# A change to a kernel

A Trainium2 kernel in Tile. Each change is traced through the code before it is run; then its result is given, and at the end why.

## The inputs

From the reference program:

~~~python
D_MODEL = 1024
BATCH = 1
SEQ = 256
DEPTH = 2
CHUNK = 64
Q_BLOCK = 128
N_A_LAYERS = DEPTH // 2
N_B_LAYERS = DEPTH - N_A_LAYERS
D_FF = 2816
D_RNN = D_MODEL
N_LRU_BLOCKS = 8
LRU_BLOCK = D_RNN // N_LRU_BLOCKS
CONV_WIDTH = 4
LRU_C = 8.0
N_HEADS = 8
HEAD_DIM = D_MODEL // (2 * N_HEADS)
ROPE_THETA = 10000.0
EPS = 1e-6
SUBLN_EPS = 1e-5
kernel_name = "hybrid_rglru_diffattn_yoco_macaron"
~~~

The reference program's inputs, by name, type and shape:

~~~text
x: float32 [1, 256, 1024]
ffn1_norm: float32 [2, 1024]
ffn1_w_gate: float32 [2, 1024, 2816]
ffn1_w_up: float32 [2, 1024, 2816]
ffn1_w_down: float32 [2, 2816, 1024]
ffn2_norm: float32 [2, 1024]
ffn2_w_gate: float32 [2, 1024, 2816]
ffn2_w_up: float32 [2, 1024, 2816]
ffn2_w_down: float32 [2, 2816, 1024]
mix_norm: float32 [2, 1024]
rec_w_in: float32 [1, 1024, 2048]
rec_conv_w: float32 [1, 4, 1024]
rec_conv_b: float32 [1, 1024]
rec_w_a: float32 [1, 8, 128, 128]
rec_b_a: float32 [1, 1024]
rec_w_x: float32 [1, 8, 128, 128]
rec_b_x: float32 [1, 1024]
rec_lambda: float32 [1, 1024]
rec_w_out: float32 [1, 1024, 1024]
kv_norm: float32 [1024]
w_k: float32 [1024, 1024]
w_v: float32 [1024, 1024]
k_norm: float32 [64]
lambda_k1: float32 [64]
lambda_k2: float32 [64]
attn_w_q: float32 [1, 1024, 1024]
q_norm: float32 [1, 64]
lambda_q1: float32 [1, 64]
lambda_q2: float32 [1, 64]
sub_norm: float32 [1, 128]
attn_w_o: float32 [1, 1024, 1024]
~~~

## The kernel

This version passes the check below.

~~~python
import math
from contextlib import ExitStack
import numpy as np
import concourse.bass as bass
import concourse.bacc as bacc
import concourse.tile as tile
from concourse import mybir
from concourse.bass_utils import run_bass_kernel_spmd
from concourse._compat import with_exitstack
F32 = mybir.dt.float32
F32R = mybir.dt.float32r
BF16 = mybir.dt.bfloat16
AF = mybir.ActivationFunctionType
ALU = mybir.AluOpType
AX = mybir.AxisListType
P = 128
D = 1024
KD = 8
T = 256
NT = 2
FF = 2816
NF = 22
NH = 8
HD = 64
EPS = 1e-6
SUBLN_EPS = 1e-5
FG = 2
REC_STEPS = (
    "W R0s W R1s R2s R3s R4m L0a L1a R5s R6m W L2s L3s R7s G0m D0 L4m L5m L6m L7a G1s E0 E1 G2m E2 "
    "G3s M0 E3 D1 H4a M1 M2 E4 M3 H6m O0 M4 E5 M5 W W O1 E6 M6 E7 O2 O3 M7"
).split()
ATT_STEPS = (
    "Q0mm K0ss K1mm S0mm S1mm Q1ss V0mm A0 S2ms S3ms A2 V1sm S4mm S5mm O0 A4 O1 O2 A6 O3 O4 O5"
).split()
REC_OUT = "0m 1m 23m 45m 67s"
ATT_OUT = "0m 1m 23m 45m 67s"
TABLE = {AF.Silu: "silu", AF.Sigmoid: "sigmoid", AF.Exp: "exp", AF.Tanh: "exp", AF.Sqrt: "sqrt",
         AF.Gelu_apprx_tanh: "gelu"}
LAMBDA_INIT = 0.8 - 0.6 * math.exp(-0.3 * 1)
V_F1 = (0, 8)
V_F2 = (16, 24)
V_MIX = (32, 40)
V_KV = 48
V_CW = 56
V_CB = 88
V_BA = 96
V_BX = 104
V_SUB = 112
V_LAM = 113
NV = 121
R_COS = 384
R_SIN = 512
NR = 640
RW = 2048
GW = 1024
RB = 3
GB = 6
DA = 1
SA = 2
DM = (8, 8, 8, 7)
MB = 4
SB = 2
AB = 2
B_GU = NF * KD * 2
B_DN = NF * KD
B_FFN = B_GU + B_DN
O_FFN0 = 0
O_AX = O_FFN0 + B_FFN
O_REC = O_AX + 16
O_FFN1 = O_REC + 192
O_FFN2 = O_FFN1 + B_FFN
O_QKV = O_FFN2 + B_FFN
O_FFN3 = O_QKV + 256
NBLK = O_FFN3 + B_FFN
NRAW = NBLK // 16
O_FFN = (O_FFN0, O_FFN1, O_FFN2, O_FFN3)
def offsets(steps, o):
    at = {}
    for step in steps:
        size = {"R": KD, "G": KD, "P": 2 * KD, "H": 2 * KD, "O": KD, "Q": 4 * KD, "K": 4 * KD, "V": 4 * KD}.get(step[0], 0)
        if size:
            at[step[:2]] = o
            o += size
    at["end"] = o
    return at
@with_exitstack
def trunk(ctx: ExitStack, tc, xT, wts, vec, rows, eye, out):
    nc = tc.nc
    const = ctx.enter_context(tc.tile_pool(name="const", bufs=1))
    act = ctx.enter_context(tc.tile_pool(name="act", bufs=1))
    wk = ctx.enter_context(tc.tile_pool(name="wk", bufs=2))
    raws = ctx.enter_context(tc.tile_pool(name="raws", bufs=RB))
    wsp = ctx.enter_context(tc.tile_pool(name="wsp", bufs=GB))
    psm = ctx.enter_context(tc.tile_pool(name="psm", bufs=MB, space=bass.MemoryType.PSUM))
    psa = ctx.enter_context(tc.tile_pool(name="psa", bufs=AB, space=bass.MemoryType.PSUM))
    xa = const.tile([P, KD + KD * T], F32, name="xa")
    x = [xa[:, KD + k * T:KD + (k + 1) * T] for k in range(KD)]
    vt = const.tile([P, NV], F32, name="vt")
    rw = const.tile([P, NR], F32, name="rw")
    ident = const.tile([P, P], F32, name="ident")
    ones = const.tile([P, P], F32, name="ones")
    mhalf = const.tile([P, 16], F32, name="mhalf")
    ebase = const.tile([P, 8], F32, name="ebase")
    granules = {}
    raw_tiles = {}
    load = {}
    def fetch(r):
        raw_tiles[r] = raw = raws.tile([P, RW], F32, name="raw")
        if r < 2:
            for q in range(2):
                h = q * GW + GW // 2
                first = r == 0 and q == 0
                if first:
                    nc.sync.dma_start(out=raw[:, 0:h], in_=wts[r][:, 0:h])
                c = slice(KD * (not first) + (4 * r + 2 * q) * T, KD + (4 * r + 2 * q + 2) * T)
                nc.sync.dma_start(out=xa[:, c], in_=xT[:, c])
                c = slice(h if first else q * GW, (q + 1) * GW)
                nc.sync.dma_start(out=raw[:, c], in_=wts[r][:, c])
        else:
            load["last"] = nc.sync.dma_start(out=raw, in_=wts[r])
    def split(g, run=lambda fn, **kw: fn(**kw)):
        r, gidx = g // 2, g % 2
        if r not in raw_tiles:
            fetch(r)
        raw = raw_tiles[r]
        if r == O_AX // 16:
            if gidx == 0:
                load["ax"] = act.tile([P, 2, RW], F32R, name="xk")
            hi = load["ax"][:, 0, gidx * GW:(gidx + 1) * GW]
            lo = load["ax"][:, 1, gidx * GW:(gidx + 1) * GW]
        else:
            hi = wsp.tile([P, GW], F32R, name="whi")
            lo = wsp.tile([P, GW], F32R, name="wlo")
        n = 2 if g == 0 else 1
        w = GW // n
        for q in range(n):
            a = raw[:, gidx * GW + q * w:gidx * GW + (q + 1) * w]
            c = slice(q * w, (q + 1) * w)
            run(nc.scalar.copy, out=hi[:, c], in_=a)
            nc.vector.tensor_tensor(out=lo[:, c], in0=a, in1=hi[:, c].bitcast(F32), op=ALU.subtract)
        granules[g] = (hi, lo)
    def wblk(b, n=1):
        for r in range(b // 16, min(b // 16 + 1 + DA, NRAW)):
            if r not in raw_tiles:
                fetch(r)
        for g in range(b // 8, min(b // 8 + 1 + SA, 2 * NRAW, 2 * (b // 16 + 1 + DA))):
            if g not in granules:
                split(g)
        hi, lo = granules[b // 8]
        c = slice((b % 8) * P, (b % 8 + n) * P)
        return hi[:, c], lo[:, c]
    def mm2(ps, b, xs, start, stop):
        wh, wl = wblk(b)
        nc.tensor.matmul(out=ps, lhsT=wh, rhs=xs, start=start, stop=False)
        nc.tensor.matmul(out=ps[:, 0, :], lhsT=wl, rhs=xs[:, 0, :], start=False, stop=stop)
    def mm3(ps, b, xs, start, stop):
        wh, wl = wblk(b)
        nc.tensor.matmul(out=ps, lhsT=wh, rhs=xs[:, 0, :], start=start, stop=False)
        nc.tensor.matmul(out=ps, lhsT=wh, rhs=xs[:, 1, :], start=False, stop=False)
        return nc.tensor.matmul(out=ps, lhsT=wl, rhs=xs[:, 0, :], start=False, stop=stop)
    def tail(ps, scale=1.0):
        b = w1()
        nc.scalar.activation(b, ps[:, 1, :], AF.Copy, scale=scale)
        return b
    def head_plus_tail(dst, ps):
        b = tail(ps)
        nc.vector.tensor_tensor(out=dst, in0=ps[:, 0, :], in1=b, op=ALU.add)
    def bank(shape, tag="m"):
        if tag == "a":
            return psa.tile(shape, F32, name="aux")
        if tag == "s":
            return psm.tile(shape, F32, name="sc", bufs=SB)
        return psm.tile(shape, F32, name="mm")
    def split_scaled(dst, src, gain):
        nc.scalar.activation(dst[:, 0, :], src, AF.Copy, scale=gain)
        nc.vector.scalar_tensor_tensor(out=dst[:, 1, :], in0=src, scalar=gain, in1=dst[:, 0, :].bitcast(F32),
                                       op0=ALU.mult, op1=ALU.subtract)
    def split_plain(dst, src):
        nc.scalar.copy(out=dst[:, 0, :], in_=src)
        nc.vector.tensor_tensor(out=dst[:, 1, :], in0=src, in1=dst[:, 0, :].bitcast(F32), op=ALU.subtract)
    last = {}
    def follow(fn, *args, **kw):
        if "act" in last:
            with tc.issue_after(last["act"].ins):
                last["act"] = fn(*args, **kw)
        else:
            last["act"] = fn(*args, **kw)
    def lut(out, in_, func, **kw):
        name = TABLE[func]
        if last.get("table") != name:
            last["table"] = name
            follow(nc.scalar.preload_act_table, func)
        follow(nc.scalar.activation, out, in_, func, **kw)
    acc_state = {}
    def sumsq(k, pool=False):
        if k == 0:
            acc = wk.tile([P, T], F32, name="acc", bufs=1)
            acc_state["t"] = acc
            nc.scalar.activation(acc, x[0], AF.Square)
        else:
            sq = w1()
            nc.scalar.activation(sq, x[k], AF.Square)
            eng = nc.gpsimd if pool else nc.vector
            eng.tensor_tensor(out=acc_state["t"], in0=acc_state["t"], in1=sq, op=ALU.add)
    def rstd(name, bcast=True):
        acc = acc_state["t"]
        ps = psa.tile([P, 512], F32, name="aux")
        for t in range(NT):
            nc.tensor.matmul(out=ps[:, t:t + 1], lhsT=acc[:, t * P:(t + 1) * P], rhs=ones[:, 0:1],
                             start=True, stop=True)
        v = wk.tile([P, NT], F32, name="rv")
        nc.vector.tensor_scalar(v, ps[:, 0:NT], 1.0 / D, EPS, op0=ALU.mult, op1=ALU.add)
        rt = const.tile([P, NT], F32, name=f"rt_{name}")
        nc.gpsimd.tensor_tensor(out=rt, in0=v, in1=mhalf[:, 0:NT], op=ALU.pow)
        if not bcast:
            return rt, None
        diag = w1()
        for t in range(NT):
            nc.vector.tensor_scalar(diag[:, t * P:(t + 1) * P], ident, rt[:, t:t + 1], None, op0=ALU.mult)
        pb = psa.tile([P, 512], F32, name="aux")
        nc.tensor.matmul(out=pb[:, 0:T], lhsT=ones, rhs=diag, start=True, stop=True)
        rb = wk.tile([P, T], F32, name="rb")
        nc.scalar.copy(out=rb, in_=pb[:, 0:T])
        return rt, rb
    def new_xs(pre="xs"):
        if pre == "xk":
            t = act.tile([P, KD, 2, T], F32R, name="xk")
            return [t[:, k] for k in range(KD)]
        return [act.tile([P, 2, T], F32R, name=f"{pre}{k}") for k in range(KD)]
    def slot(i, shape, dt):
        return act.tile(shape, dt, name=f"b{i}")
    def w1(shape=(P, T), dt=F32):
        return wk.tile(list(shape), dt, name="w1", bufs=10)
    def w2(shape, dt=F32):
        return wk.tile(list(shape), dt, name="w2", bufs=6)
    xs = new_xs()
    nc.vector.memset(ones, 1.0)
    nc.gpsimd.memset(mhalf, -0.5)
    nc.gpsimd.memset(ebase, math.e)
    follow(nc.scalar.preload_act_table, AF.Silu)
    last["table"] = "silu"
    warm = ones.bitcast(BF16)
    pw = psa.tile([P, 2 * P], F32, name="aux")
    for i in range(18):
        nc.tensor.matmul(out=pw, lhsT=warm[:, 0:P], rhs=warm, start=True, stop=True)
    wblk(0)
    wblk(16)
    nc.sync.dma_start(out=ident, in_=eye)
    nc.sync.dma_start(out=vt[:, 0:V_LAM], in_=vec[:, 0:V_LAM])
    for k in range(KD):
        split_scaled(xs[k], x[k], xa[:, k:k + 1])
    for k in range(KD):
        sumsq(k)
    def ffn(i, xs, rb_fn, after, hook=None):
        rb = None
        hs = []
        o = O_FFN[i]
        pair = {}
        def finish(f, ps):
            t12 = w2([P, 2, T])
            for j in range(2):
                head_plus_tail(t12[:, j, :], ps[j])
            nc.vector.tensor_tensor(out=t12, in0=t12, in1=rb.unsqueeze(1).broadcast_to([P, 2, T]), op=ALU.mult)
            s = w1()
            lut(s, t12[:, 0, :], AF.Silu)
            h = w1()
            nc.vector.tensor_tensor(out=h, in0=s, in1=t12[:, 1, :], op=ALU.mult)
            if f % 2 == 0:
                pair["t"] = slot(f // 2, [P, 2, 2, T], F32R)
            split_plain(pair["t"][:, f % 2], h)
            hs.append(pair["t"][:, f % 2])
        pss = {}
        for f in range(NF):
            pss[f] = ps = [bank([P, 2, T], "mms"[f % 3]) for _ in range(2)]
            if f < FG:
                if f == FG - 1:
                    for k in range(KD):
                        for ff in range(FG):
                            for j in range(2):
                                mm2(pss[ff][j], o + k * 2 * FG + ff * 2 + j, xs[k], k == 0, k == KD - 1)
            else:
                for k in range(KD):
                    for j in range(2):
                        mm2(ps[j], o + f * 16 + k * 2 + j, xs[k], k == 0, k == KD - 1)
            if f < FG - 1:
                continue
            if f == FG - 1:
                _, rb = rb_fn()
                for ff in range(FG):
                    finish(ff, pss.pop(ff))
            else:
                finish(f, pss.pop(f))
            if hook and f == 5:
                hook()
        o += B_GU
        for d in range(KD):
            if d < DM[i]:
                ps = psm.tile([P, 2, T], F32, name="mm")
                for f in range(NF):
                    mm2(ps, o + d * NF + f, hs[f], f == 0, f == NF - 1)
                b = tail(ps, 0.5)
                nc.vector.scalar_tensor_tensor(out=x[d], in0=ps[:, 0, :], scalar=0.5, in1=x[d],
                                               op0=ALU.mult, op1=ALU.add)
                nc.vector.tensor_tensor(out=x[d], in0=x[d], in1=b, op=ALU.add)
            else:
                ps = psm.tile([P, T], F32, name="mm")
                for f in range(NF):
                    mm3(ps, o + d * NF + f, hs[f], f == 0, f == NF - 1)
                nc.vector.scalar_tensor_tensor(out=x[d], in0=ps, scalar=0.5, in1=x[d], op0=ALU.mult, op1=ALU.add)
            after(d)
            if i == 0 and d == 4:
                wblk(O_AX)
    def out_proj(at, ins, plan):
        groups = [[int(d) for d in g[:-1]] for g in plan.split()]
        n = sum(step[0] == "O" for step in at)
        ps = {}
        def first(k):
            if not ps:
                for g, p in zip(groups, plan.split()):
                    t = bank([P, len(g), T], p[-1])
                    for q, d in enumerate(g):
                        ps[d] = t[:, q, :]
            for d in range(KD):
                mm3(ps[d], at["O%d" % k] + d, ins[k], k == 0 and any(d == g[0] for g in groups), False)
        def second(after):
            for g in groups:
                for d in g:
                    for k in range(n, KD):
                        mm3(ps[d], at["end"] + d * (KD - n) + k - n, ins[k], False, k == KD - 1 and d == g[-1])
                for d in g:
                    nc.vector.tensor_tensor(out=x[d], in0=ps[d], in1=x[d], op=ALU.add)
                    after(d)
        return first, second
    def prep(xs_new, voff, pool=False):
        def f(d):
            split_scaled(xs_new[d], x[d], vt[:, voff + d:voff + d + 1])
            sumsq(d, pool)
        return f
    sp = const.tile([P, KD], F32, name="sp")
    nsp8 = const.tile([P, KD], F32, name="nsp8")
    sp4 = const.tile([P, KD], F32, name="sp4")
    lamt = const.tile([P, 1], F32, name="lamt")
    nlam = const.tile([P, 1], F32, name="nlam")
    gcos = [const.tile([P, NT, HD], F32, name=f"gc{qi}") for qi in range(2)]
    gsin = [const.tile([P, NT, HD], F32, name=f"gs{qi}") for qi in range(2)]
    rt_ = rw[:, 0:6 * HD].rearrange("p (a d) -> p a d", d=HD)
    def small():
        with tc.issue_after(load["last"].ins):
            nc.sync.dma_start(out=vt[:, V_LAM:NV], in_=vec[:, V_LAM:NV])
            nc.sync.dma_start(out=rw, in_=rows)
        s1 = wk.tile([P, KD], F32, name="s1")
        s2 = wk.tile([P, KD], F32, name="s2")
        s3 = wk.tile([P, KD], F32, name="s3")
        lamv = vt[:, V_LAM:V_LAM + KD]
        nc.vector.tensor_scalar(s1, lamv, -1.0, None, op0=ALU.mult)
        nc.vector.tensor_tensor(out=s2, in0=s1, in1=lamv, op=ALU.min)
        nc.gpsimd.tensor_tensor(out=s3, in0=ebase, in1=s2, op=ALU.pow)
        nc.vector.tensor_scalar(s2, s3, 2.0, None, op0=ALU.add)
        nc.vector.reciprocal(s2, s2)
        nc.vector.tensor_tensor(out=s3, in0=s3, in1=s2, op=ALU.mult)
        nc.vector.tensor_tensor(out=s2, in0=s3, in1=s3, op=ALU.mult)
        nc.vector.tensor_scalar(sp, s2, 1.0 / 17.0, 1.0 / 15.0, op0=ALU.mult, op1=ALU.add)
        for n in (13, 11, 9, 7, 5, 3, 1):
            nc.vector.tensor_tensor(out=sp, in0=sp, in1=s2, op=ALU.mult)
            nc.vector.tensor_scalar(sp, sp, 1.0 / n, None, op0=ALU.add)
        nc.vector.scalar_tensor_tensor(out=sp, in0=sp, scalar=2.0, in1=s3, op0=ALU.mult, op1=ALU.mult)
        nc.vector.scalar_tensor_tensor(out=sp, in0=s1, scalar=0.0, in1=sp, op0=ALU.max, op1=ALU.add)
        nc.vector.tensor_scalar(nsp8, sp, -8.0, None, op0=ALU.mult)
        nc.vector.tensor_scalar(sp4, sp, 4.0, None, op0=ALU.mult)
        lp = wk.tile([P, 2, HD], F32, name="lp")
        nc.vector.tensor_tensor(out=lp, in0=rt_[:, 2:4, :], in1=rt_[:, 4:6, :], op=ALU.mult)
        ls = wk.tile([P, 2], F32, name="ls")
        nc.vector.reduce_sum(ls, lp, axis=AX.X)
        nc.gpsimd.tensor_tensor(out=ls, in0=ebase[:, 0:2], in1=ls, op=ALU.pow)
        nc.vector.tensor_tensor(out=lamt, in0=ls[:, 0:1], in1=ls[:, 1:2], op=ALU.subtract)
        nc.vector.tensor_scalar(nlam, lamt, -1.0, -LAMBDA_INIT, op0=ALU.mult, op1=ALU.add)
        for qi in range(2):
            gc, gs = gcos[qi], gsin[qi]
            for t in range(NT):
                cs = rw[:, R_COS + t * HD:R_COS + (t + 1) * HD]
                sn = rw[:, R_SIN + t * HD:R_SIN + (t + 1) * HD]
                nc.gpsimd.tensor_tensor(out=gc[:, t, :], in0=cs, in1=rt_[:, qi, :], op=ALU.mult)
                nc.gpsimd.tensor_tensor(out=gs[:, t, 0:32], in0=sn[:, 0:32], in1=rt_[:, qi, 32:64], op=ALU.mult)
                nc.gpsimd.tensor_tensor(out=gs[:, t, 32:64], in0=sn[:, 32:64], in1=rt_[:, qi, 0:32], op=ALU.mult)
                if qi == 0:
                    nc.gpsimd.tensor_scalar(gc[:, t, :], gc[:, t, :], HD ** -0.5, None, op0=ALU.mult)
                    nc.gpsimd.tensor_scalar(gs[:, t, :], gs[:, t, :], HD ** -0.5, None, op0=ALU.mult)
    xs_mix = new_xs()
    ffn(0, xs, lambda: rstd("f10"), prep(xs_mix, V_MIX[0]), small)
    def recurrent(xs, rb_fn, after):
        rb = None
        pend = {}
        zr = [slot(4 + g, [P, 4, T], F32) for g in range(2)]
        ix = [slot(6 + g, [P, 4, T], F32) for g in range(2)]
        rbuf = [act.tile([P, 2, 3 + T], F32, name=f"rbuf{i}") for i in range(2)]
        for i in range(2):
            nc.vector.memset(rbuf[i][:, :, 0:3], 0.0)
        def proj(b, tag, n, dst):
            nonlocal rb
            ps = bank([P, n, T], tag)
            for q in range(n):
                for k in range(KD):
                    last["pe"] = mm3(ps[:, q, :], b + q * KD + k, xs[k], k == 0 and q == 0,
                                     k == KD - 1 and q == n - 1)
            if rb is None:
                _, rb = rb_fn()
            nc.vector.tensor_tensor(out=dst, in0=ps, in1=rb.unsqueeze(1).broadcast_to([P, n, T]), op=ALU.mult)
        def conv(j, b, tag, n):
            rp = rbuf[j // n % 2]
            proj(b, tag, n, rp[:, 0:n, 3:3 + T])
            for q in range(n):
                taps(j + q, rp[:, q, :])
        def taps(j, rp):
            xcj = w1()
            for q in range(4):
                w = vt[:, V_CW + q * KD + j:V_CW + q * KD + j + 1]
                if q == 0:
                    nc.scalar.activation(xcj, rp[:, 0:T], AF.Identity, scale=w, bias=vt[:, V_CB + j:V_CB + j + 1])
                else:
                    nc.vector.scalar_tensor_tensor(out=xcj, in0=rp[:, q:q + T], scalar=w, in1=xcj,
                                                   op0=ALU.mult, op1=ALU.add)
            xcs = w2([P, 2, T], F32R)
            split_plain(xcs, xcj)
            pend[j] = (xcj, xcs)
        def lru(j, tag):
            g, jj = j // 4, j % 4
            xcj, xcs = pend.pop(j)
            pg = bank([P, 2, T], tag)
            with tc.issue_after(last["pe"].ins):
                for u in range(2):
                    mm3(pg[:, u, :], O_AX + u * KD + j, xcs, u == 0, u == 1)
            lut(zr[g][:, jj, :], pg[:, 0, :], AF.Sigmoid, bias=vt[:, V_BA + j:V_BA + j + 1])
            i = w1()
            lut(i, pg[:, 1, :], AF.Sigmoid, bias=vt[:, V_BX + j:V_BX + j + 1])
            nc.vector.tensor_tensor(out=ix[g][:, jj, :], in0=i, in1=xcj, op=ALU.mult)
        def decay(g):
            av = slot(8 + g, [P, 4, T], F32)
            for q in range(4):
                j = 4 * g + q
                z = zr[g][:, q, :]
                lut(av[:, q, :], z, AF.Exp, scale=nsp8[:, j:j + 1])
                lut(z, z, AF.Tanh, scale=sp4[:, j:j + 1])
                nc.vector.scalar_tensor_tensor(out=ix[g][:, q, :], in0=av[:, q, :], scalar=1.0, in1=ix[g][:, q, :],
                                               op0=ALU.add, op1=ALU.mult)
            lut(zr[g], zr[g], AF.Sqrt)
            for q in range(4):
                h = ix[g][:, q, :]
                nc.vector.tensor_tensor(out=h, in0=h, in1=zr[g][:, q, :], op=ALU.mult)
                nc.vector.tensor_tensor_scan(h, av[:, q, :], h, 0.0, op0=ALU.mult, op1=ALU.add)
        gs = []
        pair = {}
        def gate(j, b, tag, n):
            proj(b, tag, n, gel[j // 4][:, j % 4:j % 4 + n, :])
        def gelu(j):
            t = gel[j // 4][:, j % 4, :]
            lut(t, t, AF.Gelu_apprx_tanh)
        def merge(j):
            h = ix[j // 4][:, j % 4, :]
            nc.vector.tensor_tensor(out=h, in0=h, in1=gel[j // 4][:, j % 4, :], op=ALU.mult)
            if j % 2 == 0:
                pair["t"] = slot(j // 2, [P, 2, 2, T], F32R)
            hi, lo = pair["t"][:, j % 2, 0, :], pair["t"][:, j % 2, 1, :]
            nc.vector.tensor_copy(hi, h)
            nc.vector.tensor_tensor(out=lo, in0=h, in1=hi.bitcast(F32), op=ALU.subtract)
            gs.append(pair["t"][:, j % 2])
        gel = [slot(10, [P, 4, T], F32), slot(11, [P, 4, T], F32)]
        at = offsets(REC_STEPS, O_REC)
        first, second = out_proj(at, gs, REC_OUT)
        for step in REC_STEPS:
            kind = step[0]
            if kind == "W":
                split(max(granules) + 1, follow)
                continue
            j = int(step[1])
            if kind in "RP":
                conv(j, at[step[:2]], step[2], "RP".index(kind) + 1)
            elif kind in "GH":
                gate(j, at[step[:2]], step[2], "GH".index(kind) + 1)
            elif kind == "L":
                lru(j, step[2])
            else:
                {"D": decay, "M": merge, "E": gelu, "O": first}[kind](j)
        second(after)
    xs_f20 = new_xs()
    recurrent(xs_mix, lambda: rstd("mix0"), prep(xs_f20, V_F2[0]))
    xs_f11 = new_xs()
    xkv = new_xs("xk")
    pr1 = prep(xs_f11, V_F1[1])
    def after_l0(d):
        pr1(d)
        split_scaled(xkv[d], x[d], vt[:, V_KV + d:V_KV + d + 1])
    ffn(1, xs_f20, lambda: rstd("f20"), after_l0)
    kvrt = {}
    def rs_l1():
        rt, rb = rstd("l1")
        kvrt["t"] = rt
        return rt, rb
    xs_q = new_xs()
    ffn(2, xs_f11, rs_l1, prep(xs_q, V_MIX[1]))
    def attention(xs, rt_q, rt_kv, after):
        qkT = {}
        for i, nm in enumerate(("q", "k")):
            for n in range(2):
                qkT[nm, n] = slot(6 + 2 * i + n, [P, 4, T], F32)
        vv = []
        for t in range(NT):
            vt_ = slot(4 + t, [P, 2, 512], F32)
            vv.append([vt_[:, 0], vt_[:, 1]])
        facq = [wk.tile([P, NT, 8], F32, name=f"facq{n}", bufs=1) for n in range(2)]
        def qk_post(nm, ps, rt, t, n):
            qi = 0 if nm == "q" else 1
            sq = w2([P, 8, HD])
            nc.scalar.activation(sq, ps, AF.Square, scale=rt[:, t:t + 1])
            ss = wk.tile([P, 8], F32, name="ss")
            nc.vector.reduce_sum(ss, sq, axis=AX.X)
            nc.vector.tensor_scalar(ss, ss, 1.0 / HD, EPS, op0=ALU.mult, op1=ALU.add)
            if nm == "q":
                fac = facq[n][:, t, :]
            else:
                fac = wk.tile([P, 8], F32, name="fac")
            nc.gpsimd.tensor_tensor(out=fac, in0=ss, in1=mhalf[:, 0:8], op=ALU.pow)
            nc.vector.tensor_scalar(fac, fac, rt[:, t:t + 1], None, op0=ALU.mult)
            tn = w2([P, 8, HD])
            if nm == "q":
                nc.scalar.copy(out=tn, in_=ps.rearrange("p (g d) -> p g d", d=HD))
            else:
                nc.vector.tensor_tensor(out=tn, in0=ps.rearrange("p (g d) -> p g d", d=HD),
                                        in1=fac.unsqueeze(2).broadcast_to([P, 8, HD]), op=ALU.mult)
            rr = w2([P, 8, HD])
            gs, gc = gsin[qi], gcos[qi]
            nc.gpsimd.tensor_tensor(out=rr[:, :, 0:32], in0=tn[:, :, 32:64],
                                    in1=gs[:, t, 0:32].unsqueeze(1).broadcast_to([P, 8, 32]), op=ALU.mult)
            nc.gpsimd.tensor_tensor(out=rr[:, :, 32:64], in0=tn[:, :, 0:32],
                                    in1=gs[:, t, 32:64].unsqueeze(1).broadcast_to([P, 8, 32]), op=ALU.mult)
            nc.vector.tensor_tensor(out=tn, in0=tn, in1=gc[:, t, :].unsqueeze(1).broadcast_to([P, 8, HD]),
                                    op=ALU.mult)
            nc.vector.tensor_tensor(out=tn, in0=tn, in1=rr, op=ALU.add)
            pt = psa.tile([P, 512], F32, name="aux")
            for hh in range(4):
                nc.tensor.transpose(pt[:, hh * P:(hh + 1) * P], tn[:, 2 * hh:2 * hh + 2, :], ident)
            nc.scalar.copy(out=qkT[nm, n][:, :, t * P:(t + 1) * P], in_=pt.rearrange("p (h q) -> p h q", q=P))
        def proj(nm, o, src, rt, n, tags):
            pst = [bank([P, 512], tags[t]) for t in range(NT)]
            for k in range(KD):
                hi, lo = wblk(o + k * 4, 4)
                for t in range(NT):
                    xh = src[k][:, 0, t * P:(t + 1) * P]
                    xl = src[k][:, 1, t * P:(t + 1) * P]
                    nc.tensor.matmul(out=pst[t], lhsT=xh, rhs=hi, start=k == 0, stop=False)
                    nc.tensor.matmul(out=pst[t], lhsT=xh, rhs=lo, start=False, stop=False)
                    nc.tensor.matmul(out=pst[t], lhsT=xl, rhs=hi, start=False, stop=k == KD - 1)
            r = rt() if callable(rt) else rt
            for t in range(NT):
                if nm == "v":
                    nc.scalar.activation(vv[t][n], pst[t], AF.Copy, scale=r[:, t:t + 1])
                else:
                    qk_post(nm, pst[t], r, t, n)
        rq = {}
        def rtq():
            if "t" not in rq:
                rq["t"] = rt_q()[0]
            return rq["t"]
        pT = {}
        r0 = {}
        ats = []
        def softmax(t, h0, nh, tags):
            nk = P * (t + 1)
            n, j = h0 // 4, h0 % 4
            pc = [bank([P, nh, nk], tags[c]) for c in range(2)]
            qs = qkT["q", n][:, j:j + nh]
            ks = qkT["k", n][:, j:j + nh]
            for hh in range(nh):
                for c in range(2):
                    cs = slice(c * HD, (c + 1) * HD)
                    nc.tensor.matmul(out=pc[c][:, hh, :], lhsT=qs[cs, hh, t * P:(t + 1) * P],
                                     rhs=ks[cs, hh, 0:nk], start=True, stop=True)
            fq = facq[n].rearrange("p t (h c) -> p t h c", c=2)[:, t, j:j + nh, :]
            mx = wk.tile([P, 2, 4], F32, name="mx")
            sm = wk.tile([P, 2, 4], F32, name="sm")
            pr = []
            for c in range(2):
                nc.vector.memset(pc[c][0:HD, :, nk - HD:nk], -1.0e30)
                nc.vector.reduce_max(mx[:, c, 0:nh], pc[c], axis=AX.X, negate=True)
                nc.vector.tensor_tensor(out=mx[:, c, 0:nh], in0=mx[:, c, 0:nh], in1=fq[:, :, c], op=ALU.mult)
                p = w2([P, nh, nk])
                pr.append(p)
                for i in range(nh):
                    lut(p[:, i, :], pc[c][:, i, :], AF.Exp, bias=mx[:, c, i:i + 1],
                                         scale=fq[:, i, c:c + 1], accum_out=sm[:, c, i:i + 1])
            ra = wk.tile([P, 2, 4], F32, name="ra", bufs=4)
            nc.vector.reciprocal(ra[:, :, 0:nh], sm[:, :, 0:nh])
            for i in range(nh):
                r0[t, h0 + i] = ra[:, 0, i:i + 1]
            rm = wk.tile([P, 4], F32, name="rm")
            nc.vector.scalar_tensor_tensor(out=rm[:, 0:nh], in0=ra[:, 1, 0:nh], scalar=nlam[:, 0:1], in1=sm[:, 0, 0:nh],
                                           op0=ALU.mult, op1=ALU.mult)
            pt = psa.tile([P, nh, nk], F32, name="aux")
            for i in range(nh):
                nc.vector.scalar_tensor_tensor(out=pr[0][:, i, :], in0=pr[1][:, i, :], scalar=rm[:, i:i + 1],
                                               in1=pr[0][:, i, :], op0=ALU.mult, op1=ALU.add)
                for b in range(t + 1):
                    nc.tensor.transpose(pt[:, i, b * P:(b + 1) * P], pr[0][:, i, b * P:(b + 1) * P], ident)
            if len(ats) % 2 == 0:
                ats.append(slot(10 if len(ats) % 4 == 0 else 11, [P, 2, 512], F32))
            else:
                ats.append(ats[-1])
            at = ats[-1][:, (len(ats) - 1) % 2, :].rearrange("p (h q) -> p h q", h=nh)
            nc.scalar.copy(out=at, in_=pt)
            for i in range(nh):
                pT[t, h0 + i] = at[:, i, :]
        os_ = []
        opair = []
        for i in range(4):
            pair = slot(i, [P, 2, 2, T], F32R)
            opair.append(pair)
            os_ += [pair[:, 0], pair[:, 1]]
        def av(h0):
            po = psa.tile([P, 4, P], F32, name="aux")
            for i in range(2):
                h = h0 + i
                for t in range(NT):
                    for b in range(t + 1):
                        nc.tensor.matmul(out=po[:, 2 * i + t, :], lhsT=pT[t, h][:, b * P:(b + 1) * P],
                                         rhs=vv[b][h // 4][:, (h % 4) * P:(h % 4 + 1) * P],
                                         start=b == 0, stop=b == t)
            ss = wk.tile([P, 4], F32, name="oss")
            rr = wk.tile([P, 4], F32, name="orr")
            o = w2((P, 4, P))
            for i in range(4):
                r = r0[i % 2, h0 + i // 2]
                nc.scalar.activation(o[:, i, :], po[:, i, :], AF.Square, scale=r, accum_out=ss[:, i:i + 1])
                nc.vector.tensor_scalar(rr[:, i:i + 1], r, 1.0 - LAMBDA_INIT, None, op0=ALU.mult)
            nc.vector.tensor_scalar(ss, ss, 1.0 / P, SUBLN_EPS, op0=ALU.mult, op1=ALU.add)
            fr = wk.tile([P, 4], F32, name="ofr")
            nc.gpsimd.tensor_tensor(out=fr, in0=ss, in1=mhalf[:, 0:4], op=ALU.pow)
            nc.vector.tensor_tensor(out=fr, in0=fr, in1=rr, op=ALU.mult)
            for i in range(4):
                nc.scalar.activation(o[:, i, :], po[:, i, :], AF.Copy, scale=fr[:, i:i + 1])
            pt = psa.tile([P, 2, T], F32, name="aux")
            for i in range(4):
                nc.tensor.transpose(pt[:, i // 2, (i % 2) * P:(i % 2 + 1) * P], o[:, i, :], ident)
            pair = opair[h0 // 2]
            g = vt[:, V_SUB:V_SUB + 1]
            nc.scalar.activation(pair[:, :, 0, :], pt, AF.Copy, scale=g)
            nc.vector.scalar_tensor_tensor(out=pair[:, :, 1, :], in0=pt, scalar=g, in1=pair[:, :, 0, :].bitcast(F32),
                                           op0=ALU.mult, op1=ALU.subtract)
        at = offsets(ATT_STEPS, O_QKV)
        first, second = out_proj(at, os_, ATT_OUT)
        for step in ATT_STEPS:
            kind, a = step[0], int(step[1])
            if kind == "Q":
                proj("q", at[step[:2]], xs, rtq, a, step[2:])
            elif kind in "KV":
                proj(kind.lower(), at[step[:2]], xkv, rt_kv, a, step[2:])
            elif kind == "S":
                softmax(0 if a % 3 == 0 else 1, 4 * (a // 3) + (0, 0, 2)[a % 3], 4 if a % 3 == 0 else 2, step[2:])
            else:
                {"A": av, "O": first}[kind](a)
        second(after)
    xs_f21 = new_xs()
    attention(xs_q, lambda: rstd("mix1", bcast=False), kvrt["t"], prep(xs_f21, V_F2[1], True))
    def store(d):
        nc.sync.dma_start(out=out[:, d * T:(d + 1) * T], in_=x[d])
    ffn(3, xs_f21, lambda: rstd("f21"), store)
def kernel(**inp):
    g = {k: np.asarray(v) for k, v in inp.items()}
    f = np.float32
    def seq(a):
        return [a.reshape(-1, P, P)]
    def blocks(w, n0=0, n1=None):
        a = w.reshape(w.shape[0] // P, P, w.shape[1] // P, P).transpose(2, 0, 1, 3)
        return a[n0:n1]
    def ffn_blocks(l, n):
        gate = blocks(g[f"{n}_w_gate"][l])
        up = blocks(g[f"{n}_w_up"][l])
        a = np.stack([gate, up], axis=2)
        first = a[:FG].transpose(1, 0, 2, 3, 4)
        return seq(first) + seq(a[FG:]) + seq(blocks(g[f"{n}_w_down"][l]))
    def halves(w):
        return w.reshape(KD, P, 2, 4, P).transpose(2, 0, 3, 1, 4).reshape(2, 32, P, P)
    def mixer(steps, parts, w_out):
        last = blocks(w_out)
        a, n = [], 0
        for step in steps:
            if step[0] in parts:
                a += seq(parts[step[0]][int(step[1])])
            elif step[0] == "O":
                a += seq(last[:, int(step[1])])
                n += 1
        return a + seq(last[:, n:])
    order = ffn_blocks(0, "ffn1")
    order += seq(g["rec_w_a"][0]) + seq(g["rec_w_x"][0])
    w_in = blocks(g["rec_w_in"][0])
    rec = {"R": w_in[KD:], "G": w_in[:KD]}
    rec["P"] = [rec["R"][j:j + 2] for j in range(KD)]
    rec["H"] = [rec["G"][j:j + 2] for j in range(KD)]
    order += mixer(REC_STEPS, rec, g["rec_w_out"][0])
    order += ffn_blocks(0, "ffn2")
    order += ffn_blocks(1, "ffn1")
    order += mixer(ATT_STEPS, {"Q": halves(g["attn_w_q"][0]), "K": halves(g["w_k"]), "V": halves(g["w_v"])},
                   g["attn_w_o"][0])
    order += ffn_blocks(1, "ffn2")
    wts = np.concatenate(order, axis=0).reshape(NRAW, 16, P, P).transpose(0, 2, 1, 3).reshape(NRAW, P, RW)
    def cols(v):
        return np.asarray(v).reshape(-1, P).T
    vec = np.concatenate(
        [cols(g["ffn1_norm"][0]), cols(g["ffn1_norm"][1]), cols(g["ffn2_norm"][0]), cols(g["ffn2_norm"][1]),
         cols(g["mix_norm"][0]), cols(g["mix_norm"][1]), cols(g["kv_norm"])]
        + [cols(g["rec_conv_w"][0, q]) for q in range(4)]
        + [cols(g["rec_conv_b"][0]), cols(g["rec_b_a"][0]), cols(g["rec_b_x"][0]), cols(g["sub_norm"][0]),
           cols(g["rec_lambda"][0])], axis=1)
    rows = np.broadcast_to(
        np.stack([g["q_norm"][0], g["k_norm"], g["lambda_q1"][0], g["lambda_q2"][0],
                  g["lambda_k1"], g["lambda_k2"]])[None], (P, 6, HD))
    inv = (10000.0 ** (-np.arange(0, HD, 2) / float(HD))).astype(f)
    ang = np.arange(T, dtype=f)[:, None] * inv[None, :]
    ang = np.concatenate([ang, ang], axis=1)
    sgn = np.concatenate([-np.ones(HD // 2, f), np.ones(HD // 2, f)])
    cos = np.cos(ang).astype(f)
    sin = (np.sin(ang) * sgn).astype(f)
    def toks(a):
        return a.reshape(NT, P, HD).transpose(1, 0, 2).reshape(P, NT * HD)
    rows = np.concatenate([rows.reshape(P, 6 * HD), toks(cos), toks(sin)], axis=1)
    arrays = {
        "xT": np.concatenate([cols(g["ffn1_norm"][0]),
                              g["x"][0].T.reshape(KD, P, T).transpose(1, 0, 2).reshape(P, KD * T)], axis=1),
        "wts": wts,
        "vec": vec,
        "rows": rows,
        "eye": np.eye(P, dtype=f),
    }
    arrays = {k: np.ascontiguousarray(v) for k, v in arrays.items()}
    nc = bacc.Bacc("TRN2", target_bir_lowering=False, num_devices=1)
    args = [nc.dram_tensor(k, v.shape, mybir.dt.from_np(v.dtype), kind="ExternalInput").ap()
            for k, v in arrays.items()]
    out = nc.dram_tensor("outT", (P, KD * T), F32, kind="ExternalOutput").ap()
    with tile.TileContext(nc, schedule_with_timeline_sim=True) as tc:
        trunk(tc, *args, out)
    r = run_bass_kernel_spmd(nc, [arrays], core_ids=[0])
    o = np.asarray(r.results[0]["outT"])
    return np.ascontiguousarray(o.reshape(P, KD, T).transpose(2, 1, 0).reshape(1, T, D))
~~~

## The check

Each version is built for the chip and then run in the instruction-level simulator with its race detector on. The run must end, and the outputs must be finite and agree with the reference within bounds. A version can fail by a data race, a semaphore race, a deadlock, NaN or inf, wrong values, a read of memory that it has not written, or a refusal by the build. The simulator fills memory that was never written with NaN and refuses most reads of bytes that still belong to an earlier tile. Tile gives a tile its slot at its first write; tiles of one tag take their slots in the order in which the code first writes them, while other ready work may be reordered; a deadlock over slots is found when the kernel is built.

## Change 1, to the kernel above

~~~diff
--- before.py
+++ after.py
@@ -74,6 +74,260 @@
 NBLK = O_FFN3 + B_FFN
 NRAW = NBLK // 16
 O_FFN = (O_FFN0, O_FFN1, O_FFN2, O_FFN3)
+START = {"tensor": 1040, "scalar": 720, "vector": 820, "gpsimd": 720, "sync": 720}
+HOP = 94
+HOLD = 60
+class Op:
+    __slots__ = ("i", "eng", "fn", "a", "k", "pitch", "lat", "deps", "outs", "users", "tiles", "n", "start", "fin", "tail", "port")
+def is_ap(v):
+    return hasattr(v, "tensor") and hasattr(v, "ap")
+def width(v):
+    n = 1
+    for _, c in v.ap[1:]:
+        n *= c
+    return n
+def region(v):
+    size = mybir.dt.size(v.dtype)
+    row = v.ap[0][0]
+    lo = v.offset % row if row else v.offset
+    hi = lo + sum(s * (c - 1) for s, c in v.ap[1:]) + 1
+    if v.space == bass.MemoryType.PSUM:
+        return 0, 1 << 20
+    return lo * size, hi * size
+def cost(op):
+    k, out = op.k, op.outs[0] if op.outs else None
+    ins = [v for v in list(op.a) + list(k.values()) if is_ap(v) and not any(v is o for o in op.outs)]
+    psum = [v for v in ins if v.space == bass.MemoryType.PSUM]
+    n = width(out) if out is not None else 1
+    if op.eng == "tensor":
+        if op.fn == "transpose":
+            return 109, 220
+        m = width(k["rhs"])
+        if k["rhs"].dtype == BF16:
+            return m / 2.4 + 3, m / 2.4 + 175
+        if k["rhs"].dtype == F32R:
+            return 0.4508 * m + 2.6, 0.4508 * m + 165
+        p = 4 * m / 2.4 + 3 if m > 8 else 222
+        if k["lhsT"].ap[0][1] <= HD:
+            p /= 2
+        return p, p + 170
+    if op.eng == "scalar":
+        if op.fn == "preload_act_table":
+            return 1294, 1283
+        scaled = is_ap(k.get("scale")) or is_ap(k.get("bias"))
+        p = n / 1.2 + ((65 + 20 * scaled) if psum else (100 + 85 * scaled))
+        lat = n / 1.2 + (172 if psum else 195 + 90 * scaled)
+        return (p + 93, lat + 200) if len(op.outs) > 1 else (p, lat)
+    if op.eng == "vector":
+        if op.fn in ("reduce_sum", "reduce_max"):
+            n = width(ins[0])
+        if op.fn == "tensor_copy":
+            return n / 1.92 + 67, n / 1.92 + 155
+        if op.fn == "memset":
+            return n / 0.96 + 10, n / 0.96 + 50
+        if op.fn == "tensor_tensor_scan":
+            return n * 2 / 0.96 + 55, n * 2 / 0.96 + 140
+        rate = 0.96
+        if op.fn == "tensor_scalar" and not psum:
+            rate = 1.92
+        scalar = op.fn in ("tensor_scalar", "scalar_tensor_tensor") and len(ins) > (1 if op.fn == "tensor_scalar" else 2)
+        return n / rate + (125 if scalar else 68), n / rate + (210 if scalar else 153)
+    if op.eng == "gpsimd":
+        if op.fn == "memset":
+            return 30, 100
+        if k.get("op") == ALU.pow:
+            return 300 + 170 * n, 340 + 170 * n
+        return 120 + 2.14 * n, 160 + 2.14 * n
+    return 420, 0
+class Recorder:
+    def __init__(self, nc):
+        self.nc = nc
+        self.ops = []
+        self.hist = {}
+        self.tiles = {}
+        self.seen = {}
+        self.last = {}
+        self.key = None
+        for name in START:
+            setattr(self, name, Queue(self, name))
+    def depend(self, op, j):
+        if j is not None and j != op.i:
+            op.deps.add(j)
+    def add(self, eng, fn, a, k):
+        op = Op()
+        op.i, op.eng, op.fn, op.a, op.k = len(self.ops), eng, fn, a, k
+        op.deps, op.users, op.tiles = set(), [], set()
+        op.outs = [v for v in ([k["out"]] if "out" in k else list(a[:1])) + [k.get("accum_out")] if is_ap(v)]
+        ins = [v for v in list(a) + list(k.values()) if is_ap(v) and not any(v is o for o in op.outs)]
+        op.pitch, op.lat = cost(op)
+        op.port = False
+        if eng in ("vector", "gpsimd"):
+            big = [v for v in ins if v.space != bass.MemoryType.PSUM and width(v) > 1]
+            one = fn in ("tensor_scalar", "tensor_copy")
+            op.port = len(big) >= (1 if one else 2) and k.get("op") != ALU.pow and fn != "memset"
+        for v, w in [(v, False) for v in ins] + [(v, True) for v in op.outs]:
+            if v.space == bass.MemoryType.DRAM:
+                continue
+            name = v.tensor.name
+            lo, hi = region(v)
+            if name not in self.hist:
+                self.hist[name] = []
+                t = v.tensor
+                self.tiles[name] = dict(tag=t.tag, bufs=t.tag_meta.bufs, acc=set(), k=self.seen.setdefault(t.tag, 0))
+                self.seen[t.tag] += 1
+            for j, l, h, ww in self.hist[name]:
+                if (w or ww) and l < hi and lo < h:
+                    self.depend(op, j)
+            if w:
+                self.hist[name] = [x for x in self.hist[name] if not (lo <= x[1] and x[2] <= hi)]
+            self.hist[name].append((op.i, lo, hi, w))
+            self.tiles[name]["acc"].add(op.i)
+            op.tiles.add(name)
+        for key in [eng] * (eng in ("tensor", "sync")) + [self.key] * (self.key is not None):
+            self.depend(op, self.last.get(key))
+            self.last[key] = op.i
+        self.ops.append(op)
+        return op
+    def tails(self):
+        ops = self.ops
+        extra = {}
+        by = {}
+        for name, t in self.tiles.items():
+            by.setdefault(t["tag"], []).append(t)
+        for ts in by.values():
+            for a, b in zip(ts, ts[ts[0]["bufs"]:]):
+                first = min(b["acc"])
+                for j in a["acc"]:
+                    if j < first:
+                        extra.setdefault(first, set()).add(j)
+        for op in ops:
+            op.tail = 0
+            op.n = len(op.deps)
+            for j in op.deps:
+                ops[j].users.append(op.i)
+        for op in reversed(ops):
+            op.tail += op.pitch
+            for j in op.deps | extra.get(op.i, set()):
+                p = ops[j]
+                w = 0 if p.eng == op.eng else p.lat + HOP - p.pitch + (4000 if p.eng == "sync" else 0)
+                p.tail = max(p.tail, op.tail + w)
+    def plan(self):
+        ops = self.ops
+        self.tails()
+        left = {n: len(t["acc"]) for n, t in self.tiles.items()}
+        free = {}
+        unplaced = {}
+        for n, t in self.tiles.items():
+            free.setdefault(t["tag"], [0] * t["bufs"])
+            unplaced.setdefault(t["tag"], set()).add(t["k"])
+        now = dict(START)
+        ready = {e: [] for e in START}
+        pe = [op.i for op in ops if op.eng == "tensor"]
+        at = 0
+        dma = port = 0
+        done = [False] * len(ops)
+        rdy = {}
+        placed = set()
+        def when(op):
+            r = 0
+            for j in op.deps:
+                p = ops[j]
+                r = max(r, p.start + p.pitch if p.eng == op.eng else p.fin + HOP)
+            return r
+        def slots(op):
+            r = 0
+            for n in op.tiles - placed:
+                t = self.tiles[n]
+                f = free[t["tag"]]
+                ahead = sum(1 for q in unplaced[t["tag"]] if q < t["k"])
+                if len(f) <= ahead:
+                    return None
+                r = max(r, f[ahead] + HOP if f[ahead] else 0)
+            return r
+        for op in ops:
+            if not op.n:
+                ready[op.eng].append(op.i)
+                rdy[op.i] = 0
+        order = []
+        while len(order) < len(ops):
+            best = None
+            total = now["tensor"] + (ops[pe[at]].tail if at < len(pe) else 0)
+            soon = []
+            t = now["tensor"]
+            for p in pe[at:at + 14]:
+                t += ops[p].pitch
+                for u in ops[p].users:
+                    c = ops[u]
+                    if c.eng != "tensor" and all(j == p or done[j] for j in c.deps):
+                        soon.append((t - ops[p].pitch + ops[p].lat + HOP, c))
+            for e in START:
+                cand = []
+                for i in ready[e]:
+                    op = ops[i]
+                    s = 0 if op.tiles <= placed else slots(op)
+                    if s is None:
+                        continue
+                    s = max(now[e], rdy[i], s)
+                    if op.port:
+                        s = max(s, port)
+                    cand.append((s, op))
+                if not cand:
+                    continue
+                first = min(s for s, _ in cand)
+                s, op = max(((s, c) for s, c in cand if s <= first + HOLD), key=lambda x: x[1].tail)
+                held = False
+                if e in ("vector", "scalar"):
+                    for r, c in cand + [x for x in soon if x[1].eng == e]:
+                        if s < r < s + op.pitch and c.tail > op.tail and total - c.tail < s + op.pitch:
+                            held = True
+                best = min(best, (held, s, e, op.i)) if best else (held, s, e, op.i)
+            _, s, e, i = best
+            op = ops[i]
+            op.start, op.fin = s, s + op.lat
+            if e == "sync":
+                v = op.k["out"]
+                rows = v.ap[0][1]
+                nb = width(v) * 4
+                begin = max(s + 1100 + (800 if s < 1000 else 0), dma)
+                dma = begin + rows / 16 * (nb / 25.6 + 2)
+                op.fin = dma + 1050
+            if op.port:
+                port = max(port, s + (op.lat if e == "gpsimd" else op.pitch))
+            now[e] = s + op.pitch
+            for n in op.tiles - placed:
+                t = self.tiles[n]
+                ahead = sum(1 for q in unplaced[t["tag"]] if q < t["k"])
+                free[t["tag"]].pop(ahead)
+                unplaced[t["tag"]].discard(t["k"])
+            placed |= op.tiles
+            ready[e].remove(i)
+            done[i] = True
+            order.append(op)
+            if e == "tensor":
+                at += 1
+            for u in op.users:
+                c = ops[u]
+                c.n -= 1
+                if not c.n:
+                    ready[c.eng].append(u)
+                    rdy[u] = when(c)
+            for n in op.tiles:
+                left[n] -= 1
+                if not left[n]:
+                    t = self.tiles[n]
+                    free[t["tag"]].append(max(ops[j].fin for j in t["acc"]))
+                    free[t["tag"]].sort()
+        return order
+    def emit(self, tc):
+        order = self.plan()
+        with tc.manual_schedule():
+            for op in order:
+                getattr(getattr(self.nc, op.eng), op.fn)(*op.a, **op.k)
+class Queue:
+    def __init__(self, rec, name):
+        self.rec, self.name = rec, name
+    def __getattr__(self, fn):
+        return lambda *a, **k: self.rec.add(self.name, fn, a, k)
 def offsets(steps, o):
     at = {}
     for step in steps:
@@ -85,7 +339,7 @@
     return at
 @with_exitstack
 def trunk(ctx: ExitStack, tc, xT, wts, vec, rows, eye, out):
-    nc = tc.nc
+    nc = Recorder(tc.nc)
     const = ctx.enter_context(tc.tile_pool(name="const", bufs=1))
     act = ctx.enter_context(tc.tile_pool(name="act", bufs=1))
     wk = ctx.enter_context(tc.tile_pool(name="wk", bufs=2))
@@ -118,7 +372,7 @@
                 nc.sync.dma_start(out=raw[:, c], in_=wts[r][:, c])
         else:
             load["last"] = nc.sync.dma_start(out=raw, in_=wts[r])
-    def split(g, run=lambda fn, **kw: fn(**kw)):
+    def split(g):
         r, gidx = g // 2, g % 2
         if r not in raw_tiles:
             fetch(r)
@@ -136,7 +390,7 @@
         for q in range(n):
             a = raw[:, gidx * GW + q * w:gidx * GW + (q + 1) * w]
             c = slice(q * w, (q + 1) * w)
-            run(nc.scalar.copy, out=hi[:, c], in_=a)
+            nc.scalar.copy(out=hi[:, c], in_=a)
             nc.vector.tensor_tensor(out=lo[:, c], in0=a, in1=hi[:, c].bitcast(F32), op=ALU.subtract)
         granules[g] = (hi, lo)
     def wblk(b, n=1):
@@ -179,18 +433,13 @@
         nc.scalar.copy(out=dst[:, 0, :], in_=src)
         nc.vector.tensor_tensor(out=dst[:, 1, :], in0=src, in1=dst[:, 0, :].bitcast(F32), op=ALU.subtract)
     last = {}
-    def follow(fn, *args, **kw):
-        if "act" in last:
-            with tc.issue_after(last["act"].ins):
-                last["act"] = fn(*args, **kw)
-        else:
-            last["act"] = fn(*args, **kw)
     def lut(out, in_, func, **kw):
-        name = TABLE[func]
-        if last.get("table") != name:
-            last["table"] = name
-            follow(nc.scalar.preload_act_table, func)
-        follow(nc.scalar.activation, out, in_, func, **kw)
+        nc.key = "lut"
+        if last.get("table") != TABLE[func]:
+            last["table"] = TABLE[func]
+            nc.scalar.preload_act_table(func)
+        nc.scalar.activation(out, in_, func, **kw)
+        nc.key = None
     acc_state = {}
     def sumsq(k, pool=False):
         if k == 0:
@@ -237,7 +486,9 @@
     nc.vector.memset(ones, 1.0)
     nc.gpsimd.memset(mhalf, -0.5)
     nc.gpsimd.memset(ebase, math.e)
-    follow(nc.scalar.preload_act_table, AF.Silu)
+    nc.key = "lut"
+    nc.scalar.preload_act_table(AF.Silu)
+    nc.key = None
     last["table"] = "silu"
     warm = ones.bitcast(BF16)
     pw = psa.tile([P, 2 * P], F32, name="aux")
@@ -345,9 +596,8 @@
     gsin = [const.tile([P, NT, HD], F32, name=f"gs{qi}") for qi in range(2)]
     rt_ = rw[:, 0:6 * HD].rearrange("p (a d) -> p a d", d=HD)
     def small():
-        with tc.issue_after(load["last"].ins):
-            nc.sync.dma_start(out=vt[:, V_LAM:NV], in_=vec[:, V_LAM:NV])
-            nc.sync.dma_start(out=rw, in_=rows)
+        nc.sync.dma_start(out=vt[:, V_LAM:NV], in_=vec[:, V_LAM:NV])
+        nc.sync.dma_start(out=rw, in_=rows)
         s1 = wk.tile([P, KD], F32, name="s1")
         s2 = wk.tile([P, KD], F32, name="s2")
         s3 = wk.tile([P, KD], F32, name="s3")
@@ -400,7 +650,7 @@
             ps = bank([P, n, T], tag)
             for q in range(n):
                 for k in range(KD):
-                    last["pe"] = mm3(ps[:, q, :], b + q * KD + k, xs[k], k == 0 and q == 0,
+                    mm3(ps[:, q, :], b + q * KD + k, xs[k], k == 0 and q == 0,
                                      k == KD - 1 and q == n - 1)
             if rb is None:
                 _, rb = rb_fn()
@@ -426,9 +676,8 @@
             g, jj = j // 4, j % 4
             xcj, xcs = pend.pop(j)
             pg = bank([P, 2, T], tag)
-            with tc.issue_after(last["pe"].ins):
-                for u in range(2):
-                    mm3(pg[:, u, :], O_AX + u * KD + j, xcs, u == 0, u == 1)
+            for u in range(2):
+                mm3(pg[:, u, :], O_AX + u * KD + j, xcs, u == 0, u == 1)
             lut(zr[g][:, jj, :], pg[:, 0, :], AF.Sigmoid, bias=vt[:, V_BA + j:V_BA + j + 1])
             i = w1()
             lut(i, pg[:, 1, :], AF.Sigmoid, bias=vt[:, V_BX + j:V_BX + j + 1])
@@ -469,7 +718,7 @@
         for step in REC_STEPS:
             kind = step[0]
             if kind == "W":
-                split(max(granules) + 1, follow)
+                split(max(granules) + 1)
                 continue
             j = int(step[1])
             if kind in "RP":
@@ -662,6 +911,7 @@
     def store(d):
         nc.sync.dma_start(out=out[:, d * T:(d + 1) * T], in_=x[d])
     ffn(3, xs_f21, lambda: rstd("f21"), store)
+    nc.emit(tc)
 def kernel(**inp):
     g = {k: np.asarray(v) for k, v in inp.items()}
     f = np.float32
~~~

### Trace

1. Hunks, in order.
 - New code: `Op`, `region`, `cost`, `Recorder`, `Queue`. Engine calls are stored, planned, then re-issued by `emit` under `tc.manual_schedule()`.
 - `nc = Recorder(tc.nc)` in `trunk`.
 - `split` loses its `run` argument, and scalar copies lose their ordering edge.
 - `follow` goes; `lut` and the first preload use `nc.key = "lut"`.
 - `small` and `lru` lose `tc.issue_after`. The "W" step calls `split(...)` plainly.
 - `nc.emit(tc)` ends `trunk`.
 No shape, tag, buffer count or index changes.

2. Does every operand reach the dependency tracker? `op.outs` takes `k["out"]`, else `a[:1]`, plus `accum_out`. Positional outputs here (`activation(b, ...)`, `tensor_scalar(v, ...)`, `reduce_sum(ls, ...)`, `transpose(pt[...], ...)`, `tensor_tensor_scan(h, ...)`, `memset`) all come first. Inputs are every access pattern in `a` and `k`, so `scale=`, `bias=`, `scalar=gain` and the positional `rt[:, t:t + 1]` count. An in-place operand that is the same object as the output is dropped from `ins`, but the write side conflicts with both reads and writes (`w or ww`), so it is ordered anyway.

3. Are regions right? `lo = v.offset % row`, `hi` adds `s * (c - 1)`. For `x[3]`: row 2056, lo 8+768=776, hi 1032, in bytes 3104 to 4128; `x[4]` begins at 4128, so they do not overlap and need not. Broadcast steps are 0 and add nothing. `qs[cs, hh, ...]` starts at partition 64; the modulo removes it, and partitions are ignored, which is conservative. PSUM uses the whole tile. `bitcast(F32)` of F32R keeps the element size. Pruning on a write deletes only entries contained in that write, and the write already depends on them.

4. Are tensor names unique per tile? `self.hist` is keyed by `v.tensor.name`, while many tiles carry `name="w1"`. The naming inside the builder is not printed. The code counts `self.seen[t.tag]` per new name, which only makes sense with distinct names; this stays unseen and is not guessed at.

5. Matmul order and `has_written`: could a `start=True` move across another group in one bank? `[eng] * (eng in ("tensor", "sync"))` chains every tensor op to the previous one. PE emission equals recording order, so flags in packed tiles (`out_proj` pair "23m", `proj`, `lru`) meet the same bit states. The PSUM page says the first matmul's clear covers the whole bank; this chain keeps those groups intact, and so does the whole-tile PSUM region of step 3.

6. Activation tables: with `follow` gone, can an Exp run under the wrong table? `nc.key = "lut"` is set around both the preload and the activation, and `self.last["lut"]` links them in recording order; all are scalar ops. Copy, Square and Identity stay outside the chain. The Trainium skill's ScalarE page lists copy and identity as filler in every set. The initial Silu preload is under the same key.

7. Can `plan` run dry, leaving `best` as None? A tile needs `len(f) > ahead`, where `ahead` counts lower unplaced tiles of its tag, so a later tile leaves a slot for each earlier one. Consider the first unissued op in recording order: its dependencies are earlier and done, so its tile has `ahead` 0. It needs one slot, which exists if recording order itself fits the buffers. By tag:
 - raw (3): start fetches 0, 1, 2. At d=4 of ffn 0 the last block is 461, r 28, g 57; raw 29 is wholly split (to g 59). Then `wblk(528)` fetches 33, 34 and splits 66 to 68. Raw 33 is done, 34 stays, then 30 comes: fits.
 - whi/wlo (6): start has g 0 to 4, five. At d=4: 57, 58, 59, 68, and 60 next: five. Recurrent: W gives 69; R0 reads 68 and adds 70; W gives 71; then 69 to 71 are live as R1 runs. Fits.
 - w1/w2: pending xcj/xcs peak at five after R4 and again after R6; w2 has six, w1 ten.
 - mm (4): ffn f=0,1 takes four, consumed before later reuse. `O0` takes 0, 1, 23, 45 in mm and 67 in sc; no bank user of those tags follows until `second` drains them.
 - aux (2): each user takes at most two, e.g. `po` then `pt` in `av`.
 - ra (4): S0 to S3 hold four; A2 is the last reader of S0, S1 and S2's, before S4.
 - b10: S4 reuses it after A0 and A2 have read S0 and S1.
 - xk: the lru blocks are last read in `recurrent`; xkv is written in ffn 1.
 A "W" split that must wait blocks no PE op ahead of it.

8. Does the emitted order deadlock in Tile? Slots are returned in `plan` only when `left[n]` hits 0, after every accessor has been emitted. So every wait created for a slot points to an earlier instruction in the emitted sequence, as do data waits. A total order with only backward waits has no cycle. Slot counts come from `t.tag_meta.bufs`, and no tag name is shared between two pools (const, act, wk, psm, psa, raws, wsp compared), so per-tag counting is sound.

9. Do the modelled times matter for correctness? `cost`, `port` and `HOLD` only pick among ready ops whose `op.n` is 0. A wrong estimate costs time. Real synchronisation is still generated by Tile for each emitted instruction, including two engines on one PSUM bank, such as `tail` on scalar beside the vector read of `ps[:, 0, :]`.

10. Removed edges: `small`'s two DMAs no longer follow `load["last"]` explicitly; the sync chain orders them anyway. Their readers overlap `vt[:, V_LAM:...]` and `rw` by region, so they depend on the loads. `lru`'s edge to `last["pe"]` is subsumed by the PE chain. No other use of `last["pe"]` or `last["act"]` remains.

11. Accumulation: do `acc` and `x[d]` keep their sums? Each update writes the same region, so the chain is total and values are unchanged. The next `acc` tile has one buffer; `rstd` reads the old one before any new `sumsq(0)` is recorded, and the slot is held until then.

12. Python paths: `preload_act_table(func)` yields empty outs, handled by `if op.outs`. `reduce_*` uses `ins[0]`, present. Every matmul passes `rhs` and `lhsT` by keyword. `pe[at]` is guarded by `at < len(pe)`. Closures in `Queue` bind `fn` at once. `emit` runs inside the pools' lifetime, before the ExitStack closes. `manual_schedule`, `tag_meta` and `mybir.dt.size` are builder names whose definitions are not printed.

13. Weighing: nothing found orders a write wrongly or starves a slot. The riskiest new access is the out-of-recording-order first write of a tile in a shared tag; it is closed by `if len(f) <= ahead: return None` together with release only at `if not left[n]`. The remaining doubt is the unseen builder interface. A pass is expected.

Verdict before the run: it passes the check (chance of passing: 83 in 100).

### Result

The version passed the check.

## Why change 1 passed

A near version deadlocked:

~~~text
DeadlockException: Deadlock detected!
Tile raw_1613 (needed by I-8101, InstDMACopy from kernel.py::323) is waiting for a slot of tag 'raw' (without tag= or offset=, a tile's tag is its name) of pool 'raws' (bufs=3); all of that tag's slots are held by raw_1586, raw_1597, raw_1608.
Tile orr_1602 (needed by I-8034, InstTensorScalarPtr from kernel.py::323) is waiting for a slot of tag 'orr' (without tag= or offset=, a tile's tag is its name) of pool 'wk' (bufs=2); all of that tag's slots are held by orr_1546, orr_1591.
If the tiles on a line above must be live at the same time, raise bufs= for their tag or give some of them another tag.
[cut]
~~~

From that version to this one (the hunks that bear on the fault; 3 others are left out):

~~~diff
--- before.py
+++ after.py
@@ -176,5 +176,4 @@
                 self.tiles[name] = dict(tag=t.tag, bufs=t.tag_meta.bufs, acc=set(), k=self.seen.setdefault(t.tag, 0))
                 self.seen[t.tag] += 1
-                op.new.append(name)
             for j, l, h, ww in self.hist[name]:
                 if (w or ww) and l < hi and lo < h:
@@ -184,4 +183,5 @@
             self.hist[name].append((op.i, lo, hi, w))
             self.tiles[name]["acc"].add(op.i)
+            op.tiles.add(name)
         for key in [eng] * (eng in ("tensor", "sync")) + [self.key] * (self.key is not None):
             self.depend(op, self.last.get(key))
@@ -228,4 +228,5 @@
         done = [False] * len(ops)
         rdy = {}
+        placed = set()
         def when(op):
             r = 0
@@ -236,5 +237,5 @@
         def slots(op):
             r = 0
-            for n in op.new:
+            for n in op.tiles - placed:
                 t = self.tiles[n]
                 f = free[t["tag"]]
@@ -264,5 +265,5 @@
                 for i in ready[e]:
                     op = ops[i]
-                    s = slots(op) if op.new else 0
+                    s = 0 if op.tiles <= placed else slots(op)
                     if s is None:
                         continue
@@ -294,9 +295,10 @@
                 port = max(port, s + (op.lat if e == "gpsimd" else op.pitch))
             now[e] = s + op.pitch
-            for n in op.new:
+            for n in op.tiles - placed:
                 t = self.tiles[n]
                 ahead = sum(1 for q in unplaced[t["tag"]] if q < t["k"])
                 free[t["tag"]].pop(ahead)
                 unplaced[t["tag"]].discard(t["k"])
+            placed |= op.tiles
             ready[e].remove(i)
             done[i] = True
~~~

In this version every tile's slot is charged at its first access in the planned order. The place to break is a tile whose pieces are written by independent instructions. In `av`, `nc.vector.tensor_scalar(rr[:, i:i + 1], r, ...)` makes four disjoint writes, so `add` records no dependency among them and the planner may issue any column first.

The near version attached a tile only to its recorded first access: `op.new.append(name)`. A later column had an empty `op.new`, got `s = slots(op) if op.new else 0`, and could be emitted with both slots held, while Tile took the slot at that real first write. The message fits: `orr_1602` waits from an `InstTensorScalarPtr` while `orr_1546` and `orr_1591` hold both slots. That one of the later columns went first is likely. The message also has `raw_1613` waiting; it is likely only stuck behind that wait, since a raw slot is freed only after the vector subtract in `split`, on the engine where `orr_1602` waits, but the cut message does not show the rest.

Here `op.tiles - placed` is tested and charged by whichever access comes first, then `placed |= op.tiles`. The rule, a slot at first write, comes from the check's text, and the message shows the wait.

On a chip. No chip run of this version is shown, and a pass in the simulator leaves that open.

The trace in hindsight. Step 7 holds, but did not decide it: a later tile must leave a slot for each earlier unplaced one, and the first unissued op can proceed. Steps 7, 8 and 13 reach slot accounting, and step 13 quotes `len(f) <= ahead` and `if not left[n]`, but they never ask which access places a tile; `op.tiles - placed` goes unmentioned, so the closure is partial.

False in step 7: "A2 is the last reader of S0, S1 and S2's". S1 covers heads 0 and 1 at t = 1, last read by A0; A2 reads S0 and S2. The four-slot conclusion stands.

Steps 4 and 13 left the builder's names open. The pass shows the interface works, and `raw_1586` against `raw_1597` shows names are distinct per tile.

To carry over. When a kernel plans its own issue order and counts pool slots, check that a tile's slot is charged at whichever access is issued first, above all where one tile is filled by independent disjoint writes.
